# A change to a kernel

A Trainium2 kernel in raw Bass. Each change is traced through the code before it is run; then its result is given, and at the end why.

## The inputs

From the reference program:

~~~python
D_MODEL = 1024
BATCH = 1
SEQ = 512
DEPTH = 2
CHUNK = 64
Q_BLOCK = 128
N_MIXERS = 2
N_MLA_LAYERS = (DEPTH + 1) // 2
N_GDN_LAYERS = DEPTH // 2
MLA_HEADS = D_MODEL // 128
MLA_NOPE = 128
MLA_ROPE = 64
MLA_V = 128
MLA_Q_LORA = 3 * D_MODEL // 8
MLA_KV_LORA = D_MODEL // 4
ROPE_THETA = 10000.0
GDN_HEADS = D_MODEL // 128
GDN_DK = 128
GDN_DV = 128
GDN_CONV = 4
D_FF = 4 * D_MODEL
NORM_EPS = 1e-6
MAX_POS_OFFSET = 65536
kernel_name = 'hybrid_mla_gdn_sandwich_adaln'
~~~

The reference program's inputs, by name, type and shape:

~~~text
x: float32 [1, 512, 1024]
c: float32 [1, 1024]
positions: int32 [1, 512]
ada_w: float32 [2, 1024, 6144]
ada_b: float32 [2, 6144]
sandwich_g: float32 [2, 4, 1024]
mla_w_in: float32 [1, 1024, 704]
mla_q_norm_g: float32 [1, 384]
mla_kv_norm_g: float32 [1, 256]
mla_w_uq: float32 [1, 384, 1536]
mla_w_ukv: float32 [1, 256, 2048]
mla_w_o: float32 [1, 1024, 1024]
gdn_w_in: float32 [1, 1024, 4112]
gdn_conv_w: float32 [1, 4, 3072]
gdn_a_log: float32 [1, 8]
gdn_dt_bias: float32 [1, 8]
gdn_out_norm_g: float32 [1, 128]
gdn_w_o: float32 [1, 1024, 1024]
ffn_w1: float32 [2, 1024, 4096]
ffn_w2: float32 [2, 4096, 1024]
~~~

## The kernel

This version passes the check below. Parts that the changes do not touch are left out, as marked.

~~~python
from contextlib import ExitStack
import numpy as np
import concourse.bass as bass
from concourse import mybir
F32 = mybir.dt.float32
F32R = mybir.dt.float32r
I32 = mybir.dt.int32
ALU = mybir.AluOpType
ACT = mybir.ActivationFunctionType
AX = mybir.AxisListType
P = 128
D = 1024
SEQ = 512
KD = D // P
TT = SEQ // P
# ... lines 16 to 22 left out
KQ = Q_LORA // P
KKV = KV_LORA // P
# ... lines 25 to 28 left out
QKV_W = 3 * D
# ... lines 30 to 40 left out
def constants():
# ... lines 42 to 45 left out
    for l in range(LEVELS):
        m = 1 << l
        block = np.arange(P // 2)[None, :] // m
        out[:, C_MASK + l * P // 2:C_MASK + (l + 1) * P // 2] = (j // (2 * m) == block) & (j // m % 2 == 1)
# ... lines 50 to 61 left out
def build(nc, a, out):
# ... lines 63 to 67 left out
    with root:
        sems = {}
        def sem(name):
            if name not in sems:
                sems[name] = root.enter_context(nc.semaphore(name))
            return sems[name]
        def sb(stack, name, shape, dt=F32, side="left"):
            return stack.enter_context(nc.sbuf_tensor(name, shape, dt, side=side))
        bank = [root.enter_context(nc.psum_tensor(f"bank{i}", [P, 512], F32)) for i in range(8)]
        sum_bank, mod_bank = bank[6], bank[7]
# ... lines 78 to 84 left out
        ones = sb(root, "ones", [P, P])
        coef = sb(root, "coef", [P, 2, 6 * KD])
        sq = [sb(root, f"sq{i}", [P, SEQ]) for i in range(2)]
# ... lines 88 to 92 left out
        def load_weights(sp, n, src, g=0):
# ... lines 94 to 96 left out
            for part in src if isinstance(src, list) else [src]:
                k, cols = part.shape[1:]
                dst = w_raw[n % 2][:, 0:size[n]].rearrange("p (k n) -> p k n", k=k)[:, :, at:at + cols]
                sp.dma_start(dst, part).then_inc(w_loaded[n % 2], 16)
# ... lines 101 to 110 left out
        def product(pe, ps, s_hi, s_lo, m_hi, m_lo, first, last):
            pe.matmul(ps, s_lo, m_hi, start=first, stop=False)
            pe.matmul(ps, s_hi, m_lo, start=False, stop=False)
            return pe.matmul(ps, s_hi, m_hi, start=False, stop=last)
# ... lines 115 to 119 left out
        def src_of(n):
# ... lines 121 to 135 left out
            if n < N_GWO:
                kind = (n - N_GDN) // 4
                at = 256 * ((n - N_GDN) % 4) + (D, 0, 2 * D, QKV_W + 2 * HEADS)[kind]
# ... lines 139 to 160 left out
        def load_ada(sp, m, g=0):
# ... lines 162 to 164 left out
            slot = ada_slot(m)
# ... lines 166 to 169 left out
            src = a["ada_w"][layer].rearrange("(k p) n -> p k n", p=P)[
                :, :, bass.ds(256 * (m - 24 * layer) + 2048 * g, 256)]
            sp.dma_start(ada_slots[slot], src).then_inc(ada_loaded[slot], 16)
        def ada_slot(m):
            return m if m < 6 else m % 2
        def ada_direct(pe, m):
            pe.wait_ge(ada_loaded[m], 16)
            for i in range(2):
                for k in range(KD):
                    last = pe.matmul(mod_bank[:, 2 * m + i:2 * m + i + 1], ada_slots[ada_slot(m)][:, k, P * i:P * i + P],
                                     c_act[:, k:k + 1], start=k == 0, stop=k == KD - 1)
            last.then_inc(ada_direct_done, 1)
        def first_multiply(dve, d):
# ... lines 183 to 185 left out
            for k in range(1, KD):
                dve.wait_ge(ada_step, KD * d + k)
                dve.scalar_tensor_tensor(acc, ada_slots[ada_slot(m)][:, k], c_act[:, k:k + 1], acc,
                                         ALU.mult, ALU.add).then_inc(ada_step, 1)
        def first_reduce(pe, d):
            m = ADA_SHARED[d]
            pe.wait_ge(ada_step, KD * (d + 1))
            for i in range(2):
                last = pe.matmul(mod_bank[:, 2 * m + i:2 * m + i + 1], first_acc[d][:, P * i:P * i + P], ones[:, 0:1],
                                 start=True, stop=True)
            last.then_inc(ada_reduced, 1)
        def ada_first_finish(dve):
            dve.wait_ge(ada_reduced, len(ADA_SHARED))
            dve.wait_ge(ada_direct_done, N_DIRECT)
            dve.tensor_tensor(coef[:, 0, 0:2 * ADA_FIRST], mod_bank[:, 0:2 * ADA_FIRST],
                              vec[:, V_ADAB:V_ADAB + 2 * ADA_FIRST], ALU.add).then_inc(ada_done, ADA_FIRST)
        def ada_multiply(dve, m, g=0):
# ... lines 203 to 206 left out
            for k in range(1, KD):
                dve.wait_ge(ada_step, KD * (m - N_DIRECT) + k + KD * 8 * g)
                dve.scalar_tensor_tensor(acc, ada_raw[m % 2][:, k], c_act[:, k:k + 1], acc,
                                         ALU.mult, ALU.add).then_inc(ada_step, 1)
        def ada_reduce(pe, m, g=0):
            pe.wait_ge(ada_step, KD * (m + 1 - N_DIRECT) + KD * 8 * g)
            pe.wait_ge(ada_done, m + 8 * g)
            for i in range(2):
                last = pe.matmul(mod_bank[:, i:i + 1], ada_acc[m % 2][:, P * i:P * i + P], ones[:, 0:1],
                                 start=True, stop=True)
            last.then_inc(ada_reduced, 1)
        def ada_finish(dve, m, g=0):
            dve.wait_ge(ada_reduced, m + 1 - N_DIRECT + 8 * g)
            dve.tensor_tensor(coef[:].rearrange("p l c -> p (l c)")[:, bass.ds(2 * m + 16 * g, 2)], mod_bank[:, 0:2],
                              vec[:, bass.ds(V_ADAB + 2 * m + 16 * g, 2)], ALU.add).then_inc(ada_done, 1)
# ... lines 222 to 225 left out
        def square_tiles(act, src, n, name, b=0):
            for k in range(n):
                if k >= 2:
                    act.wait_ge(sem(name + "_summed"), n * b + k - 1)
                act.activation(sq[k % 2][:], src[:, k], ACT.Square).then_inc(sem(name + "_squared"), 1)
        def sum_tiles(pe, n, name, b=0, ps=None):
            for k in range(n):
                sum_tile(pe, k, n, name, b, ps or sum_bank)
        def sum_tile(pe, k, n, name, b, ps):
            pe.wait_ge(sem(name + "_squared"), n * b + k + 1)
            for t in range(TT):
                last = pe.matmul(ps[:, t:t + 1], sq[k % 2][:, P * t:P * t + P], ones[:, 0:1],
                                 start=k == 0 and t == 0, stop=k == n - 1, skip_group_check=True)
            last.then_inc(sem(name + "_summed"), 1)
        def root_of_mean(act, n, name, scale, b=0, ps=None):
            ps = ps or sum_bank
            act.wait_ge(sem(name + "_summed"), n * (b + 1))
            act.activation(rms_tok[:, 0:TT], ps[:, 0:TT], ACT.Sqrt, bias=bias_t[:, 0:1], scale=scale).then_inc(sem(name + "_root"), 1)
# ... lines 244 to 246 left out
        def spread(pe, name, b=0, ps=None):
            ps = ps or sum_bank
            pe.wait_ge(sem(name + "_inv"), b + 1)
            for t in range(TT):
                last = pe.matmul(ps[:, P * t:P * t + P], rms_tok[:, TT + t:TT + t + 1].to_broadcast([P, P]), ident,
# ... lines 252 to 254 left out
        def scale_h(dve, b, inv_rms, hf, xr, h_hi, h_lo):
            for k in range(KD):
# ... lines 257 to 259 left out
                if k >= 1:
                    rest_h(dve, b, k - 1, hf, h_hi, h_lo)
            rest_h(dve, b, KD - 1, hf, h_hi, h_lo)
        def rest_h(dve, b, k, hf, h_hi, h_lo):
            dve.wait_ge(h_hi_ready, KD * b + k + 1)
            dve.tensor_tensor(h_lo[:, k], hf[k % 2][:], h_hi[:, k].bitcast(F32), ALU.subtract).then_inc(h_lo_ready, 1)
        def modulate_h(act, b, l, s, hf, xr, h_hi):
            fac, shift = section(l, s + 1), section(l, s)
            for k in range(KD):
                act.wait_ge(xr_ready, KD * b + k + 1)
                if k >= 2:
                    act.wait_ge(h_lo_ready, KD * b + k - 1)
                act.activation(hf[k % 2][:], xr[k % 2][:], ACT.Identity, bias=shift[:, k:k + 1],
                               scale=fac[:, k:k + 1]).then_inc(hf_ready, 1)
# ... lines 274 to 321 stand in the diff
            g_fac = section(l, s)
            dve.tensor_tensor(g_fac, g_fac, gain(l, 1 if s == 2 else 3), ALU.mult).then_inc(factors_ready, 1)
            if nxt:
                nl, ns = nxt
                dve.scalar_tensor_tensor(section(nl, ns + 1), section(nl, ns + 1), 1.0,
                                         gain(nl, 0 if ns == 0 else 2), ALU.add, ALU.mult).then_inc(factors_ready, 1)
            dve.wait_ge(factors_ready, 1 + 2 * b + (2 if nxt else 1))
            inverse_of_root(dve, "edge_y", b)
            dve.wait_ge(sem("edge_y_spread"), b + 1)
            for k in range(KD + 1):
                if k < KD:
                    if k >= 2:
                        dve.wait_ge(x_new, KD * b + k - 1)
                    dve.scalar_tensor_tensor(xr[k % 2][:], y[:, k], g_fac[:, k:k + 1], sum_bank[:],
                                             ALU.mult, ALU.mult).then_inc(yr_ready, 1)
                if k:
                    dve.wait_ge(yr_ready, KD * b + k)
                    dve.tensor_tensor(x[:, k - 1], x[:, k - 1], xr[(k - 1) % 2][:], ALU.add).then_inc(x_new, 1)
            dve.wait_ge(x_new, KD * (b + 1))
            if nxt:
# ... lines 342 to 344 left out
                inverse_of_root(dve, "edge_x", b)
                dve.wait_ge(sem("edge_x_spread"), b + 1)
                scale_h(dve, b + 1, mod_bank, hf, xr, h_hi, h_lo)
# ... lines 348 to 370 left out
        hf = [y[:, i] for i in range(2)]
# ... lines 372 to 375 left out
        def rope_dve(dve, ps, dst, base, done):
            t0, t1 = rope_t[0][:], rope_t[1][:]
            for b in range(4):
                lo, hi = 32 * b, 32 * (b ^ 1)
                dve.tensor_copy(t1[lo:lo + 32, :], ps[hi:hi + 32, :]).then_inc(done, 1)
            dve.tensor_tensor(t0, ps, cos_t[:], ALU.mult).then_inc(done, 1)
# ... lines 382 to 384 left out
            dve.tensor_tensor(dst, t0, t1, ALU.add).then_inc(done, 1)
            dve.wait_ge(done, base + 7)
        with nc.Block() as block:
            @block.sync
            def _(sp):
                sp.dma_start(const[:], a["const"]).then_inc(const_in, 16)
                for dst, src in ((v1[0:96, :], a["ada_b"].rearrange("l (k p) -> (l k) p", p=P)),
                                 (v1[96:104, :], a["c"].rearrange("b (k p) -> (b k) p", p=P)),
                                 (v1[104:107, :], a["mla_q_norm_g"].rearrange("b (k p) -> (b k) p", p=P)),
                                 (v1[107:109, :], a["mla_kv_norm_g"].rearrange("b (k p) -> (b k) p", p=P)),
                                 (v1[109:110, :], a["gdn_out_norm_g"]),
                                 (v2, a["sandwich_g"].rearrange("l s (k p) -> (l s k) p", p=P)),
                                 (v3, a["gdn_conv_w"].rearrange("b j (k p) -> (b j k) p", p=P))):
                    sp.dma_start(dst, src).then_inc(vec_in, 16)
                sp.dma_start(x_tok, a["x"][0].rearrange("(t p) d -> p t d", p=P)).then_inc(x_in, 16)
                sp.dma_start(pos_i, a["positions"].to_broadcast([P, SEQ])).then_inc(pos_in, 16)
                for m in range(ADA_FIRST - 1):
                    load_ada(sp, m)
                load_weights(sp, 0, src_of(0))
                load_ada(sp, ADA_FIRST - 1)
                load_weights(sp, 1, src_of(1))
                load_ada(sp, ADA_FIRST)
                load_ada(sp, ADA_FIRST + 1)
                for n in range(N_IN, N_UQ):
                    load_weights(sp, n + 2, src_of(n + 2))
                    load_ada(sp, n + 10)
            @block.gpsimd
            def _(pool):
                pool.memset(ones[:], 1.0).then_inc(ones_set, 1)
            @block.tensor
            def _(pe):
# ... lines 416 to 422 left out
                for k in range(KD + 2):
# ... lines 424 to 429 left out
                    if k >= 2:
                        sum_tile(pe, k - 2, KD, "first_x", 0, sum_bank)
# ... lines 432 to 448 left out
                for n in range(N_IN + 1, N_UQ):
                    pe.wait_ge(w_lo_ready, n + 1)
                    hi, lo = w_views(n, KD)
                    for i in range(2):
# ... lines 453 to 456 left out
                        ps = bank[t % 4 if t < KQ + KKV else 4]
                        for k in range(KD):
                            last = product(pe, ps[:], cols[0][:, k], cols[1][:, k], h_hi[:, k], h_lo[:, k],
                                           k == 0, k == KD - 1)
                        last.then_inc(tile_done, 1)
                        for v in (0, 1) if t == 2 else (t - 1,):
                            if v < KQ:
                                sum_tile(pe, v, KQ, "cq", 0, sum_bank)
                            else:
                                sum_tile(pe, v - KQ, KKV, "ckv", 0, bank[5])
# ... lines 467 to 471 left out
            @block.scalar
            def _(act):
# ... lines 474 to 477 left out
                for k in range(KD):
# ... lines 479 to 483 left out
                    act.activation(sq[k % 2][:], x[:, k], ACT.Square).then_inc(sem("first_x_squared"), 1)
                act.wait_ge(sem("eps_set"), 2)
                root_of_mean(act, KD, "first_x", 1 / D)
# ... lines 487 to 491 left out
                modulate_h(act, 0, 0, 0, hf, xr, h_hi)
                round_weights(act, 1)
                act.wait_ge(sin_done, 2)
                for n in range(N_IN, N_UQ):
                    for t in range(2 * n, min(2 * n + 2, KQ + KKV)):
# ... lines 497 to 499 left out
                        slot = sq[t % 2 if t < KQ else (t - KQ) % 2]
                        act.activation(slot[:], bank[t % 4][:], ACT.Square).then_inc(
# ... lines 502 to 505 left out
                root_of_mean(act, KQ, "cq", 1 / Q_LORA)
                act.wait_ge(sem("cq_inv"), 1)
                root_of_mean(act, KKV, "ckv", 1 / KV_LORA, 0, bank[5])
# ... lines 509 to 511 left out
            @block.vector
            def _(dve):
# ... lines 514 to 527 left out
                step(dve.tensor_scalar(turns, ang, 1 / two_pi, 12582912.0, ALU.mult, ALU.add), 3)
                step(dve.tensor_scalar(turns, turns, -12582912.0, None, ALU.add), 4)
                for n, part in ((5, p1), (6, p2)):
                    step(dve.scalar_tensor_tensor(ang, turns, -part, ang, ALU.mult, ALU.add), n)
                step(dve.scalar_tensor_tensor(ang, turns, -p3, ang, ALU.mult, ALU.add), 7)
                step(dve.tensor_scalar(wrap, ang, np.pi / 2, None, ALU.add), 8)
                for n, r in ((9, ang), (13, wrap)):
                    step(dve.tensor_scalar(turns, r, 1 / two_pi, 12582912.0, ALU.mult, ALU.add), n)
                    step(dve.tensor_scalar(turns, turns, -12582912.0, None, ALU.add), n + 1)
                    step(dve.scalar_tensor_tensor(r, turns, -two_pi, r, ALU.mult, ALU.add), n + 2)
# ... lines 538 to 548 left out
                dve.scalar_tensor_tensor(section(0, 1), section(0, 1), 1.0, gain(0, 0), ALU.add,
                                         ALU.mult).then_inc(factors_ready, 1)
                dve.wait_ge(sem("first_x_spread"), 1)
                scale_h(dve, 0, sum_bank, hf, xr, h_hi, h_lo)
# ... lines 553 to 559 left out
                for name, at, n in (("cq", 0, KQ), ("ckv", KQ, KKV)):
# ... lines 561 to 567 left out
                    for k in range(at, at + n):
                        g = vec[:, V_QN + k:V_QN + k + 1]
                        inv_rms = sum_bank if name == "cq" else bank[5]
# ... lines 571 to 582 left out
        with nc.Block() as block:
# ... lines 584 to 587 left out
            @block.sync
            def _(sp):
                for n in range(N_UQ, N_WO):
                    load_weights(sp, n + 2, src_of(n + 2))
                    if n in ADA_UP:
                        load_ada(sp, ADA_UP[n] + 2)
            @block.tensor
            def _(pe):
                for n in range(N_UQ, N_WO):
# ... lines 597 to 613 left out
                    else:
                        hi, lo = (v.rearrange("p k (h c) -> p k h c", h=4) for v in w_views(n, KKV))
                        for i in range(8):
                            pe.wait_ge(up_copied, copies_before(n, i) - 3)
                            for k in range(KKV):
                                ps = up_bank(n, i)[:]
                                kv = KQ + k
                                if i < 4:
                                    last = product(pe, ps, hi[:, k, i, 0:NOPE], lo[:, k, i, 0:NOPE], low_hi[:, kv],
                                                   low_lo[:, kv], k == 0, k == KKV - 1)
                                else:
                                    tok = slice(P * (i - 4), P * (i - 3))
                                    last = product(pe, ps, low_hi[:, kv, tok], low_lo[:, kv, tok], hi[:, k, :, NOPE:],
# ... lines 627 to 630 left out
            @block.scalar
            def _(act):
                for n in range(N_UQ, N_WO):
                    round_weights(act, n + 1)
                    for i in range(2 if n < N_UKV else 8):
                        act.wait_ge(tile_done, tiles_to[n] + i + 1)
                        if n < N_UKV:
                            dst = q_nope[:, 2 * (n - N_UQ) + i]
                        elif i < 4:
                            dst = k_nope[:, 4 * (n - N_UKV) + i]
                        else:
                            dst = v_tok[:, i - 4, 512 * (n - N_UKV):512 * (n - N_UKV + 1)]
                        act.activation(dst, up_bank(n, i)[:], ACT.Copy).then_inc(up_copied, 1)
            @block.vector
            def _(dve):
                rope_dve(dve, bank[4][:], k_rope[:], 0, krope_step)
                for n in range(N_UQ, N_WO):
                    rest_weights(dve, n + 1)
                    if n in ADA_UP:
                        ada_multiply(dve, ADA_UP[n])
                    if n < N_UKV:
                        dve.wait_ge(tile_done, tiles_to[n] + 3)
                        rope_dve(dve, up_bank(n, 2)[:], q_rope[:, n - N_UQ], 7 * (n - N_UQ), qrope_step)
                    if n in ADA_UP:
                        ada_finish(dve, ADA_UP[n])
# ... lines 656 to 660 left out
        with ExitStack() as st, nc.Block() as block:
# ... lines 662 to 671 left out
            @block.tensor
            def _(pe):
                def scores(i):
# ... lines 675 to 678 left out
                    ps, keys, qs = into[:, 0:P * (b + 1)], slice(0, P * (b + 1)), slice(P * b, P * b + P)
                    r = ROPE * (h % 2)
                    pe.matmul(ps, q_nope[:, h, qs], k_nope[:, h, keys], start=True, stop=False)
                    pe.matmul(ps, q_rope[r:r + ROPE, h // 2, qs], k_rope[r:r + ROPE, keys], start=False, stop=True)
                    pe.matmul(into[:, P * b:P * b + P], const[0:1, C_EARLY:C_EARLY + P],
                              const[0:1, C_LATE:C_LATE + P], start=False, stop=True,
                              skip_group_check=True).then_inc(scores_ready, 1)
# ... lines 686 to 709 left out
            @block.vector
            def _(dve):
# ... lines 712 to 744 left out
            @block.scalar
            def _(act):
                def round_head(h):
                    act.wait_ge(valued, TT * (h + 1))
                    act.activation(o_hi[:, h], bank[4 + h % 2][:], ACT.Copy).then_inc(o_rounded, 1)
                for i in range(N):
                    s, b = stat[i % 4], items[i][1]
                    act.wait_ge(bias_ready, i + 1)
                    if i >= 3:
                        act.wait_ge(turned, i - 2)
                    act.activation(prob[i % 3][:, 0:P * (b + 1)], score_bank[i % 3][:, 0:P * (b + 1)], ACT.Exp,
                                   bias=s[:, 1:2], scale=ATT_SCALE, accum_out=s[:, 2:3]).then_inc(exp_done, 1)
                    if i >= 9 and i % TT == 1:
                        round_head((i - 9) // TT)
                for h in range((N - 10) // TT + 1, HEADS):
                    round_head(h)
# ... lines 761 to 763 left out
        def out_projection_parts(name, n0, s_hi, s_lo, ada_at, edge, s_ready=None):
            copied = sem(name + "_copied")
            def op_sp(sp, start=0):
                for n in range(n0 + start, n0 + 4):
                    load_weights(sp, n + 2, src_of(n + 2))
                    for m in ada_at[n - n0]:
                        if m + 2 < 48:
                            load_ada(sp, m + 2)
            def op_pe(pe):
                for n in range(n0, n0 + 4):
                    pe.wait_ge(w_lo_ready, n + 1)
                    hi, lo = w_views(n, KD)
                    if n == n0 and s_ready:
                        for k in range(KD):
                            pe.wait_ge(s_ready, k + 1)
                            for i in range(2):
                                last = product(pe, bank[i][:], hi[:, k, P * i:P * i + P], lo[:, k, P * i:P * i + P],
# ... lines 781 to 786 stand in the diff
                            pe.wait_ge(copied, t - 3)
                        for k in range(KD):
# ... lines 789 to 800 stand in the diff
                    for i in range(2):
                        t = 2 * (n - n0) + i
                        act.wait_ge(tile_done, tiles_to[n0] + t + 1)
                        square_y(act, edge, t, bank[t % 4][:])
                        act.activation(y[:, t], bank[t % 4][:], ACT.Copy).then_inc(copied, 1)
            def op_dve(dve):
                for n in range(n0, n0 + 4):
                    rest_weights(dve, n + 1)
                    for m in ada_at[n - n0]:
# ... lines 810 to 818 stand in the diff
                    op_sp(sp)
# ... lines 820 to 828 stand in the diff
                @block.vector
                def _(dve):
                    op_dve(dve)
        out_projection("mla_o", N_WO, o_hi, o_lo, ADA_OUT, 0)
        o_stack.close()
        def mlp(name, l, n0, f_hi, f_lo, with_ada):
            edge = 2 * l
# ... lines 836 to 839 left out
            usq = [sb(u_stack, f"{name}_usq{i}", [P, SEQ], side="right") for i in range(2)]
# ... lines 841 to 849 left out
            def has_ada(j, final):
                return with_ada and (j < 4 or not final)
            with nc.Block() as block:
                @block.sync
                def _(sp):
                    def body(g, final):
                        for j in range(8):
                            if not final:
                                jj = (j + 2) % 8
                                load_weights(sp, n0 + j + 2, ffn_src(l, jj, g + (j + 2) // 8), g)
                            elif n0 + 24 + j + 2 < N_END:
                                load_weights(sp, n0 + 24 + j + 2, src_of(n0 + 24 + j + 2))
                            if has_ada(j + 2 if final else j, final):
                                load_ada(sp, ADA_MLP + j + 2, g)
                    groups(sp, body)
                @block.tensor
                def _(pe):
                    edge_pe(pe, edge, True)
                    def body(g, final):
                        for j in range(8):
                            n = n0 + j
                            pe.wait_ge(w_lo_ready, n + 1 + 8 * g)
                            hi, lo = w_views(n, KD)
                            if j == 0:
                                for k in range(KD):
                                    pe.wait_ge(h_lo_ready, KD * (edge + 1) + k + 1)
                                    for i in range(2):
                                        last = product(pe, bank[i][:], hi[:, k, P * i:P * i + P],
                                                       lo[:, k, P * i:P * i + P], f_hi[:, k], f_lo[:, k],
                                                       k == 0, k == KD - 1)
                                        if k == KD - 1:
                                            last.then_inc(tile_done, 1)
                            for i in range(2 if j else 0):
                                t = 2 * j + i
                                if j < 4:
                                    if t >= 4:
                                        pe.wait_ge(relu_done, u0 + t - 3 + 8 * g)
                                    ps, m_hi, m_lo = bank[t % 4][:], f_hi, f_lo
                                else:
                                    pe.wait_ge(y_added, y0 + t - 7 + 8 * g)
                                    ps, m_hi, m_lo = bank[4 + t % 2][:], u_hi, u_lo
                                for k in range(KD):
                                    if t == 8:
                                        pe.wait_ge(u_rest, u0 + k + 1 + 8 * g)
# ... lines 894 to 899 stand in the diff
                                ada_reduce(pe, ADA_MLP + 7, g)
# ... lines 901 to 910 stand in the diff
                    def body(g, final):
                        for j in range(8):
                            for i in range(2 if j < 4 else 0):
                                t = 2 * j + i
                                act.wait_ge(tile_done, t0 + t + 1 + 16 * g)
                                if t >= 2:
                                    act.wait_ge(u_rest, u0 + t - 1 + 8 * g)
                                act.activation(relu[t % 2][:], bank[t % 4][:], ACT.Relu).then_inc(relu_done, 1)
                                act.wait_ge(relu_done, u0 + t + 1 + 8 * g)
                                act.activation(u_hi[:, t], relu[t % 2][:], ACT.Square).then_inc(u_rounded, 1)
                            for t in range(2 * j - 8, 2 * j - 6) if final and j >= 4 else ():
                                act.wait_ge(y_added, y0 + 2 + 24 + t + 1)
                                square_y(act, edge + 1, t, y[:, t])
                            if not final or (j < 7 and n0 + 24 + j + 2 < N_END):
                                round_weights(act, n0 + j + 2, g)
                    groups(act, body)
                @block.vector
                def _(dve):
                    if l:
                        dve.wait_ge(x_back, 16)
                    edge_dve(dve, edge, (l, 2), (l, 3), usq, relu, f_hi, f_lo, n0 + 1)
                    def body(g, final):
                        for j in range(8):
                            if has_ada(j, final):
                                ada_multiply(dve, ADA_MLP + j, g)
                            if j < 4:
                                for i in range(2):
                                    t = 2 * j + i
                                    dve.wait_ge(relu_done, u0 + t + 1 + 8 * g)
                                    dve.tensor_tensor(usq[t % 2][:], relu[t % 2][:], relu[t % 2][:],
# ... lines 941 to 943 left out
                                    dve.tensor_tensor(u_lo[:, t], usq[t % 2][:], u_hi[:, t].bitcast(F32),
                                                      ALU.subtract).then_inc(u_rest, 1)
                                    if j and i == 0 and has_ada(j - 1, final):
                                        ada_finish(dve, ADA_MLP + j - 1, g)
                            else:
                                for i in range(2):
# ... lines 950 to 952 left out
                                    dve.tensor_tensor(y[:, t - 8], y[:, t - 8], bank[4 + t % 2][:],
                                                      ALU.add).then_inc(y_added, 1)
                                    if i == 0 and has_ada(j - 1, final):
                                        ada_finish(dve, ADA_MLP + j - 1, g)
                            if j == 7 and has_ada(7, final):
                                ada_finish(dve, ADA_MLP + 7, g)
                            if not final or (j < 7 and n0 + 24 + j + 2 < N_END):
# ... lines 960 to 965 left out
        GROUP = HEADS // 2
# ... lines 967 to 978 left out
        def gdn(h_hi, h_lo):
# ... lines 980 to 994 left out
            hf, xr = [lt[:, i] for i in range(2)], [lt[:, 2 + i] for i in range(2)]
# ... lines 996 to 1015 left out
            z_done, ks_ready, r_ready, vn_ready, vn_copied = (
                sem("scan_" + v) for v in ("z_done", "ks", "r", "vn", "vn_copied"))
            o_ready, up_ready, state_ready, o_squared, o_kept, o_summed, oz_ready = (
                sem("scan_" + v) for v in ("o", "up", "state", "o_squared", "o_kept", "o_summed", "oz"))
# ... lines 1020 to 1026 stand in the diff
            def group_of(v, g):
                return v[:, :, GROUP * g:GROUP * g + GROUP]
            def conv_dst(T):
                return kt[:, T] if T < FIRST_Q else q[:, T - FIRST_Q] if T < FIRST_V else v_conv[:, T % 2]
            def conv_tap(T, j):
# ... lines 1032 to 1035 left out
            with nc.Block() as block:
                @block.sync
                def _(sp):
                    sp.dma_start(w_ba, rows(a["gdn_w_in"][0], KD)[:, :, QKV_W:QKV_W + 2 * HEADS]).then_inc(gate_in, 16)
                    for i, name in enumerate(("gdn_a_log", "gdn_dt_bias")):
                        sp.dma_start(head_in[:, i], a[name].to_broadcast([P, HEADS])).then_inc(gate_in, 16)
                    for n in (n0, n0 + 1):
                        load_weights(sp, n + 2, src_of(n + 2))
                    sp.wait_ge(x_new, 2 * KD)
                    sp.dma_start(x_kept, x[:].rearrange("p k t -> p (k t)")).then_inc(x_out, 16)
                    for T in range(1, 2 * 16 - 2):
                        h = T + 1 - V_AT
                        if 0 <= h < HEADS - 1:
                            sp.wait_ge(v_scaled, h + 1)
                            sp.dma_start(v_kept[h], v_conv[:, h % 2]).then_inc(v_out[h % 2], 16)
                        if T % 2 and n0 + (T + 3) // 2 < N_GWO:
                            n = n0 + (T + 3) // 2
                            load_weights(sp, n + 2, src_of(n + 2))
                        if T == 25:
                            for h in range(HEADS - 1):
                                sp.wait_ge(w_ready, UNITS * 6 + h // 2 + 1)
                                sp.wait_ge(v_out[h % 2], 16 * (h // 2 + 1))
                                sp.dma_start(vb[:, h], v_kept[h]).then_inc(v_back[h // GROUP], 16)
                    load_weights(sp, N_GWO + 2, src_of(N_GWO + 2))
                    sp.wait_ge(x_out, 16)
                    sp.wait_ge(ks_ready, 6)
                    sp.dma_start(x[:].rearrange("p k t -> p (k t)"), x_kept).then_inc(x_back, 16)
                    op_sp(sp, 1)
                @block.tensor
                def _(pe):
# ... lines 1066 to 1078 left out
                    def sum_of(T):
# ... lines 1080 to 1082 left out
                        for t in range(TT):
                            at = 32 * (T // 8) + HEADS * t + T % 8
                            last = pe.matmul(norm_bank[:, at:at + 1], sq[T % 2][:, P * t:P * t + P], ones[:, 0:1],
# ... lines 1086 to 1209 left out
                    def sum_outputs(t, g):
# ... lines 1211 to 1213 left out
                        for i, h in enumerate(heads_of(g)):
                            at = HEADS * t + h
                            last = pe.matmul(norm_bank[:, at:at + 1], sq[g][:, P * i:P * i + P], ones[:, 0:1],
# ... lines 1217 to 1228 left out
                    for T in range(2, SCAN_AT):
                        if 0 <= T - 3 < FIRST_V:
                            sum_of(T - 3)
                        if T == 6:
                            pe.wait_ge(gate_step, 12)
                            pe.matmul(bank[3][:, 0:32], const[:, C_TRI:C_TRI + P], flat32(g_[:]), start=True, stop=True)
                            pe.matmul(bank[3][:, 32:64], ones[:], flat32(g_[:]), start=True, stop=True).then_inc(gate_pe, 1)
# ... lines 1236 to 1305 left out
                            pe.wait_ge(on_scaled, h - 2)
                        for t in range(TT):
                            last = pe.transpose(bank[4 + h % 3][:, P * t:P * t + P],
                                                o_rms[:, t, h:h + 1].to_broadcast([P, P]), ident)
                        last.then_inc(on_rows, 1)
# ... lines 1311 to 1317 stand in the diff
                    pool.wait_ge(gate_act, 9)
                    for h in range(HEADS):
                        pool.tensor_copy(tiles4(inv[:, h]), over_tiles(ident)).then_inc(inv_set, 1)
                    for h in range(HEADS):
                        d = tiles4(work[:, h % 2])
                        pool.wait_ge(diff, h + 1)
                        pool.affine_select(d, d, pattern=[[0, TT], [1, P]], compare_op=ALU.is_ge, fill=MASKED, base=0,
                                           channel_multiplier=-1).then_inc(masked, 1)
                        pool.wait_ge(gram_exp, 2 * h + 1)
                        pool.wait_ge(gram, 2 * h + 2)
                        pool.tensor_tensor(q[:, h], q[:, h], work[:, 2 + h % 2], ALU.mult).then_inc(q_decayed, 1)
                    pool.wait_ge(gram_out, 2 * HEADS)
                    pool.wait_ge(q_decayed, HEADS)
                    for b in range(2):
                        pool.memset(work[:, 2 * b:2 * b + 2], 0.0).then_inc(work_zero, 1)
                    for l in range(1, 7):
                        for b in range(2):
                            pool.wait_ge(step_ready, UNITS * (l - 1) + 2 + b + 1)
                            w = halves(work[:, 2 * b:2 * b + 2].rearrange("p i c -> p (i c)"), l, 1)
                            pool.memset(w, 0.0).then_inc(work_zero, 1)
                    for h in range(HEADS):
                        pool.wait_ge(z_done, h + 1)
# ... lines 1340 to 1346 stand in the diff
                        act.wait_ge(tile_done, tile0 + T + 1)
                        if T >= FIRST_V + 2:
                            act.wait_ge(v_out[T % 2], 16 * ((T - FIRST_V) // 2))
                        act.activation(conv_dst(T), bank[T % 2][:], ACT.Identity, scale=conv_tap(T, CONV - 1)).then_inc(
                            conv_first, 1)
# ... lines 1352 to 1354 left out
                    def square(T):
# ... lines 1356 to 1358 left out
                        act.activation(sq[T % 2][:], conv_dst(T), ACT.Square).then_inc(head_squared, 1)
# ... lines 1360 to 1379 left out
                    edge_act(act, 1, (1, 0), hf, xr, h_hi, n0 + 1, round_ba)
# ... lines 1381 to 1417 left out
                    def square_outputs(t, g):
# ... lines 1419 to 1421 left out
                        act.activation(sq[g][:], o_bank[g][:], ACT.Square).then_inc(o_squared, 1)
# ... lines 1423 to 1448 left out
                    op_act(act)
                @block.vector
                def _(dve):
# ... lines 1452 to 1457 left out
                    def convolve(T):
                        dve.wait_ge(conv_first, T + 1)
                        dst, ps = conv_dst(T), bank[T % 2]
                        for j in range(1, CONV):
                            if j > 1:
                                dve.wait_ge(conv_step, 3 * T + j - 1)
                            dve.scalar_tensor_tensor(dst[:, j:], ps[:, 0:SEQ - j], conv_tap(T, CONV - 1 - j), dst[:, j:],
                                                     ALU.mult, ALU.add).then_inc(conv_step, 1)
                    def key_squares(g):
                        dve.wait_ge(head_summed, GROUP * (g + 1))
                        ps = norm_bank[:, 0:32].rearrange("p (t h) -> p t h", h=HEADS)
                        dve.tensor_scalar(group_of(key_sq, g), group_of(ps, g), EPS, None, ALU.add).then_inc(norm_dve, 1)
                    def key_scales(g):
                        dve.wait_ge(norm_act, 2 * g + 2)
                        dve.wait_ge(gate_act, 9)
                        dve.scalar_tensor_tensor(group_of(g_key, g), group_of(key_ln, g), 0.5, group_of(g_cum, g),
                                                 ALU.mult, ALU.add).then_inc(norm_dve, 1)
# ... lines 1475 to 1514 left out
                    def add_steps(l, u):
                        dve.wait_ge(step_ready, UNITS * l + u + 1)
                        if l < 6:
                            part = halves(inv[:, 2 * u:2 * u + 2].rearrange("p i c -> p (i c)"), l, 0)
                            dve.tensor_tensor(part, part, packed(step_bank[:], l), ALU.add)
                        part = halves(inv_t[:, 2 * u:2 * u + 2].rearrange("p i c -> p (i c)"), l, 1)
                        dve.tensor_tensor(part, part, packed(step_t_bank[:], l), ALU.add).then_inc(stepped, 1)
                    edge_dve(dve, 1, (0, 5), (1, 0), hf, xr, h_hi, h_lo, n0 + 1, rest_ba)
                    for T in range(FIRST_Z + 1):
# ... lines 1524 to 1526 left out
                        if T == 2:
                            dve.wait_ge(gate_act, 3)
                            bias = head_in[:, 1:2].to_broadcast([P, TT, HEADS])
                            step(dve.tensor_tensor(t_, ba[:, :, HEADS:], bias, ALU.add), 2)
# ... lines 1531 to 1556 left out
                        if T == 3:
                            dve.wait_ge(gate_act, 5)
                            step(dve.tensor_scalar(u_, e_, 1.0, None, ALU.add), 5)
                            step(dve.scalar_tensor_tensor(e_, u_, -1.0, e_, ALU.add, ALU.subtract), 6)
                        if T == 4:
# ... lines 1562 to 1565 left out
                            step(dve.tensor_tensor(t_, t_, ln_, ALU.add), 10)
# ... lines 1567 to 1576 left out
                        if T == 18:
                            dve.wait_ge(head_summed, FIRST_V)
                            dve.tensor_scalar(flat32(q_eps[:]), norm_bank[:, 32:64], P * EPS, P * EPS * EPS, ALU.mult,
                                              ALU.add).then_inc(norm_dve, 1)
# ... lines 1581 to 1583 left out
                    def residual(t, g):
# ... lines 1585 to 1587 left out
                        for i, h in enumerate(heads_of(g)):
                            last = dve.scalar_tensor_tensor(work[:, g, P * i:P * i + P], ks_bank[:, P * i:P * i + P],
                                                            e_g[:, t, h:h + 1], vb[:, h, P * t:P * t + P], ALU.mult, ALU.add)
                        last.then_inc(r_ready, 1)
                    def next_state(t, g):
# ... lines 1593 to 1597 left out
                        for i, h in enumerate(heads_of(g)):
                            last = dve.scalar_tensor_tensor(state[:, h], state[:, h], e_end[:, t, h:h + 1],
                                                            up_bank_[:, P * i:P * i + P], ALU.mult, ALU.add)
# ... lines 1601 to 1610 left out
                    for g in range(2):
                        dve.wait_ge(o_squared, 6 + g + 1)
                        dve.wait_ge(z_done, HEADS)
                        part = (slice(None), slice(GROUP * g, GROUP * g + GROUP), slice(P * (TT - 1), SEQ))
                        dve.scalar_tensor_tensor(vb[part], tiles4(o_bank[g][:]), vec[:, V_ON:V_ON + 1], z[part],
                                                 ALU.mult, ALU.mult).then_inc(o_kept, 1)
                    dve.wait_ge(o_summed, 2 * TT)
                    dve.scalar_tensor_tensor(flat32(o_rms[:]), norm_bank[:, 0:32], 1 / P, flat32(q_eps[:]), ALU.mult,
                                             ALU.add).then_inc(on_mean, 1)
# ... lines 1620 to 1633 left out
                    op_dve(dve)
# ... lines 1635 to 1648 left out
        with ExitStack() as st, nc.Block() as block:
            xr = [sb(st, f"xr{i}_last", [P, SEQ]) for i in range(2)]
            o_tok = sb(st, "o_tok", [P, TT, D])
            back, back_copied, stored = sem("back"), sem("back_copied"), sem("stored")
            out_bank = [bank[0], bank[1], bank[2], bank[3], bank[4], bank[5], bank[7], bank[0]]
            @block.tensor
            def _(pe):
                edge_pe(pe, 3, False)
                for k in range(KD):
                    pe.wait_ge(x_new, KD * 3 + k + 1)
                    for t in range(TT):
                        i = TT * (k // 4) + t
                        if i == 7 and k == 4:
                            pe.wait_ge(back_copied, 1)
                        last = pe.transpose(out_bank[i][:, P * (k % 4):P * (k % 4) + P], x[:, k, P * t:P * t + P], ident)
                        if k % 4 == 3:
                            last.then_inc(back, 1)
            @block.scalar
            def _(act):
                edge_act(act, 3, False, None, None, None)
                for i in range(2 * TT):
                    act.wait_ge(back, i + 1)
                    act.activation(o_tok[:, i % TT, 512 * (i // TT):512 * (i // TT) + 512], out_bank[i][:],
                                   ACT.Copy).then_inc(back_copied, 1)
            @block.vector
            def _(dve):
                edge_dve(dve, 3, (1, 5), False, None, xr, None, None)
            @block.sync
            def _(sp):
                for i in range(2 * TT):
                    t, cols = i % TT, slice(512 * (i // TT), 512 * (i // TT) + 512)
                    sp.wait_ge(back_copied, i + 1)
                    sp.dma_start(out[0, P * t:P * t + P, cols], o_tok[:, t, cols]).then_inc(stored, 16)
                sp.wait_ge(stored, 16 * 2 * TT)
# ... lines 1683 to 1685 left out
def make(nc, inputs):
# ... lines 1687 to 1691 left out
    out = nc.dram_tensor("out_x", (1, SEQ, D), F32, kind="ExternalOutput").ap()
# ... lines 1693 to 1701 left out
~~~

## The check

Each version is built for the chip and then run in the instruction-level simulator with its race detector on. The run must end, and the outputs must be finite and agree with the reference within bounds. A version can fail by a data race, a semaphore race, a deadlock, NaN or inf, wrong values, a read of memory that it has not written, or a refusal by the build. The simulator fills memory that was never written with NaN and refuses most reads of bytes that still belong to an earlier tile. The race detector takes semaphore waits and drains, with what follows from them, as order. Queue order serves between TensorE's matmuls and transposes, except in the row-tile case below; on another engine it does not order a compute instruction's write after an earlier compute instruction's read, whatever the distance. It also counts as data races, when nothing orders them, two engines on one PSUM bank and 32-partition quadrant, reads included; two matmuls from different row tiles of one tiling mode into one bank and quadrant; and two Pool instructions in which different Q7 cores both read or both write the same 16 partitions, the cores being counted from each operand's start partition. A wait on an engine's compute instruction covers its earlier compute instructions. Most reads of SBUF or PSUM bytes last written under another tensor's name are refused, padding included.

## Change 1, to the kernel above

~~~diff
--- before.py
+++ after.py
@@ -274,48 +274,28 @@
                 act.wait_ge(hf_ready, KD * b + k + 1)
                 act.activation(h_hi[:, k], hf[k % 2][:], ACT.Copy).then_inc(h_hi_ready, 1)
         yr_ready, x_new, factors_ready = sem("yr_ready"), sem("x_new"), sem("factors_ready")
-        ADDS = KD - 2
         def square_y(act, b, t, src):
             if t >= 2:
-                act.wait_ge(sem("edge_y_added"), ADDS * b + t - 1)
-            act.activation(sq[min(t, 1)][:], src, ACT.Square).then_inc(sem("edge_y_squared"), 1)
-        def add_squares(pool, name, b, slots):
-            for k in range(1, KD - 1):
-                pool.wait_ge(sem(name + "_squared"), KD * b + k + 1)
-                if k >= 2:
-                    pool.wait_ge(sem(name + "_added"), ADDS * b + k - 1)
-                pool.tensor_tensor(sq[0][:], sq[0][:], slots[(k - 1) % len(slots)][:], ALU.add).then_inc(sem(name + "_added"), 1)
-        def sum_added(pe, name, b, ps):
-            for part in range(2):
-                if part == 0:
-                    pe.wait_ge(sem(name + "_added"), ADDS * (b + 1))
-                else:
-                    pe.wait_ge(sem(name + "_squared"), KD * (b + 1))
-                for t in range(TT):
-                    last = pe.matmul(ps[:, t:t + 1], sq[part][:, P * t:P * t + P], ones[:, 0:1],
-                                     start=part == 0 and t == 0, stop=part == 1, skip_group_check=True)
-            last.then_inc(sem(name + "_summed"), 1)
+                act.wait_ge(sem("edge_y_summed"), KD * b + t - 1)
+            act.activation(sq[t % 2][:], src, ACT.Square).then_inc(sem("edge_y_squared"), 1)
         def edge_pe(pe, b, nxt):
-            sum_added(pe, "edge_y", b, sum_bank)
+            sum_tile(pe, KD - 1, KD, "edge_y", b, sum_bank)
             spread(pe, "edge_y", b)
             if nxt:
-                sum_added(pe, "edge_x", b, mod_bank)
+                sum_tiles(pe, KD, "edge_x", b, mod_bank)
                 spread(pe, "edge_x", b, mod_bank)
-        def edge_pool(pool, b, hf):
-            add_squares(pool, "edge_x", b, (sq[1], hf[0]))
         def edge_act(act, b, nxt, hf, xr, h_hi, n_round=None, beside=None):
-            root_of_mean(act, 1, "edge_y", 1 / D, b)
+            root_of_mean(act, KD, "edge_y", 1 / D, b)
             if nxt:
                 round_weights(act, n_round)
                 if beside:
                     beside()
                 for k in range(KD):
                     act.wait_ge(x_new, KD * b + k + 1)
-                    if k >= 3:
-                        act.wait_ge(sem("edge_x_added"), ADDS * b + k - 2)
-                    slot = sq[0] if k == 0 else (sq[1], hf[0])[(k - 1) % 2]
-                    act.activation(slot[:], x[:, k], ACT.Square).then_inc(sem("edge_x_squared"), 1)
-                root_of_mean(act, 1, "edge_x", 1 / D, b, mod_bank)
+                    if k >= 2:
+                        act.wait_ge(sem("edge_x_summed"), KD * b + k - 1)
+                    act.activation(sq[k % 2][:], x[:, k], ACT.Square).then_inc(sem("edge_x_squared"), 1)
+                root_of_mean(act, KD, "edge_x", 1 / D, b, mod_bank)
                 modulate_h(act, b + 1, *nxt, hf, xr, h_hi)
         def edge_dve(dve, b, gate, nxt, hf, xr, h_hi, h_lo, n_round=None, beside=None):
             l, s = gate
@@ -781,6 +761,7 @@
                                                s_hi[:, k], s_lo[:, k], k == 0, k == KD - 1)
                                 if k == KD - 1:
                                     last.then_inc(tile_done, 1)
+                        sum_tile(pe, 0, KD, "edge_y", edge, sum_bank)
                     for i in range(0 if n == n0 and s_ready else 2):
                         t = 2 * (n - n0) + i
                         if t >= 4:
@@ -789,12 +770,12 @@
                             last = product(pe, bank[t % 4][:], hi[:, k, P * i:P * i + P], lo[:, k, P * i:P * i + P],
                                            s_hi[:, k], s_lo[:, k], k == 0, k == KD - 1)
                         last.then_inc(tile_done, 1)
+                        if t:
+                            sum_tile(pe, t - 1, KD, "edge_y", edge, sum_bank)
                         for m in ada_at[n - n0 - 1] if i == 0 and n > n0 else ():
                             ada_reduce(pe, m)
                 for m in ada_at[3]:
                     ada_reduce(pe, m)
-            def op_pool(pool):
-                add_squares(pool, "edge_y", edge, (sq[1],))
             def op_act(act):
                 for n in range(n0, n0 + 4):
                     round_weights(act, n + 1)
@@ -810,9 +791,9 @@
                         ada_multiply(dve, m)
                     for m in ada_at[n - n0]:
                         ada_finish(dve, m)
-            return op_sp, op_pe, op_pool, op_act, op_dve
+            return op_sp, op_pe, op_act, op_dve
         def out_projection(name, n0, s_hi, s_lo, ada_at, edge):
-            op_sp, op_pe, op_pool, op_act, op_dve = out_projection_parts(name, n0, s_hi, s_lo, ada_at, edge)
+            op_sp, op_pe, op_act, op_dve = out_projection_parts(name, n0, s_hi, s_lo, ada_at, edge)
             with nc.Block() as block:
                 @block.sync
                 def _(sp):
@@ -820,9 +801,6 @@
                 @block.tensor
                 def _(pe):
                     op_pe(pe)
-                @block.gpsimd
-                def _(pool):
-                    op_pool(pool)
                 @block.scalar
                 def _(act):
                     op_act(act)
@@ -894,6 +872,8 @@
                                     last = product(pe, ps, hi[:, k, P * i:P * i + P], lo[:, k, P * i:P * i + P],
                                                    m_hi[:, k], m_lo[:, k], k == 0, k == KD - 1)
                                 last.then_inc(tile_done, 1)
+                                if final and t > KD:
+                                    sum_tile(pe, t - KD - 1, KD, "edge_y", edge + 1, sum_bank)
                                 if i == 0 and has_ada(j - 1, final):
                                     ada_reduce(pe, ADA_MLP + j - 1, g)
                             if j == 7 and has_ada(7, final):
@@ -901,10 +881,9 @@
                     groups(pe, body)
                 @block.gpsimd
                 def _(pool):
-                    edge_pool(pool, edge, usq)
+                    pool.wait_ge(yr_ready, KD * (edge + 1))
                     for i in range(2):
                         pool.memset(y[:, 4 * i:4 * i + 4], 0.0).then_inc(y_added, 1)
-                    add_squares(pool, "edge_y", edge + 1, (sq[1],))
                 @block.scalar
                 def _(act):
                     edge_act(act, edge, (l, 3), usq, relu, f_hi, n0 + 1)
@@ -1020,7 +999,7 @@
             on_mean, on_root, on_inv, on_rows, on_scaled, on_hi, on_rest = (
                 sem("on_" + v) for v in ("mean", "root", "inv", "rows", "scaled", "hi", "rest"))
             n0, tile0 = N_GDN, tiles_to[N_GDN]
-            op_sp, op_pe, op_pool, op_act, op_dve = out_projection_parts(
+            op_sp, op_pe, op_act, op_dve = out_projection_parts(
                 "gdn_o", N_GWO, o_hi, o_lo, [[]] * 4, 2, on_rest)
             def flat32(v):
                 return v.rearrange("p t h -> p (t h)")
@@ -1311,7 +1290,6 @@
                     op_pe(pe)
                 @block.gpsimd
                 def _(pool):
-                    edge_pool(pool, 1, hf)
                     for h in range(HEADS):
                         pool.tensor_copy(tiles4(inv_t[:, h]), over_tiles(ident)).then_inc(inv_set, 1)
                     pool.wait_ge(gate_step, 15)
@@ -1340,7 +1318,6 @@
                         pool.wait_ge(o_kept, 4 + h // GROUP + 1)
                         part = slice(0, P * (TT - 1))
                         pool.tensor_tensor(vb[:, h, part], vb[:, h, part], z[:, h, part], ALU.mult).then_inc(oz_ready, 1)
-                    op_pool(pool)
                 @block.scalar
                 def _(act):
                     def first_tap(T):
~~~

### Trace

1. Hunks in order.
 - Edge helpers: `add_squares`, `sum_added`, `edge_pool` and `ADDS` go. `square_y` and `edge_act` use `sq[t % 2]` / `sq[k % 2]` and wait on `edge_y_summed` / `edge_x_summed`. `edge_pe` sums on TensorE into `sum_bank` (bank 6) and `mod_bank` (bank 7). `root_of_mean` takes n = KD.
 - `op_pe`: `sum_tile(0)` after the `s_ready` k loop, and `sum_tile(t - 1)` after each later product.
 - `op_pool` goes, with its block, its tuple entry and its unpacking.
 - mlp `tensor`: `sum_tile(t - KD - 1)` when `final and t > KD`.
 - mlp `gpsimd`: a wait `yr_ready >= KD * (edge + 1)` replaces `edge_pool`; the trailing `add_squares` goes.
 - gdn: tuple, `edge_pool` and `op_pool` go.

2. Are all eight tiles summed once per edge? In `out_projection` for mla (`s_ready` None), t=0 adds none, t=1 sums tile 0, t=4 sums tile 3, t=7 sums tile 6, and `edge_pe` sums tile 7. In gdn, t=0 and t=1 are made in the k loop, the added line sums tile 0, then t=2 sums tile 1 and t=7 sums tile 6; `edge_pe(2)` in the second mlp adds tile 7. In mlp final, t=9 sums tile 0, t=12 sums tile 3, t=15 sums tile 6, and the following `edge_pe` adds tile 7. Every edge gives 8 increments, matching `act.wait_ge(sem(name + "_summed"), n * (b + 1))` at 8, 16, 24 and 32. edge_x has b=0,1,2, contiguous.

3. Are the `sq` slots reused safely? `square_y` at t=2, b=0 waits summed >= 1, which is tile 0's read of `sq[0]`. At t=5 it waits >= 4, which is tile 3 in `sq[1]`; at t=7, >= 6, tile 5. edge_x k=0 and k=1 write both slots with no summed wait, but `root_of_mean` on the same queue first waited for edge_y_summed at 8(b+1), so tiles 6 and 7 are read. In gdn, t=0 and t=1 follow `sum_outputs` reads of `sq[g]`; ScalarE waits `tile_done` from later matmuls, and a wait covers earlier TensorE instructions. Modulation squares nothing. The slots close.

4. Can TensorE and ScalarE block each other in the projection? At mla n=n0, TensorE finishes product 1 and waits squared 1. ScalarE does `round_weights(n0+1)`, waits tile_done for t=0 and squares it. For t=2 ScalarE needs summed 1, given after product 1. For t=3 it needs summed 2, given by `sum_tile(1)` after product 2, whose squared 2 came from the preceding n. For t=7 it needs summed 6: `sum_tile(5)` after product 6. No cycle appears among these. The body of `round_weights` is left out; its slot release logically belongs to an earlier matrix, and neither a later sum nor a later square supplies that release.

5. Does VectorE add a cycle? `ada_finish` for matrix n waits on the reduce in iteration n+1, i=0, now behind `sum_tile(t-1)`. That sum needs a square from ScalarE's iteration n, whose tile_done precedes it. `rest_weights(dve, n + 1)` already ran before the finish, so TensorE can enter n+1. Closed.

6. mlp final. At t=9 TensorE issues product 9 with its tile_done, then waits for square 0. VectorE adds y[0] from t=8, ScalarE's wait `y0 + 2 + 24 + 0 + 1` passes, and square 0 lands. VectorE's `ada_finish` at j=4 needs the reduce after product 8, where t=8 > 8 is false, so no sum stands ahead of it. At t=10, `sum_tile(1)` needs y[1], produced from t=9. At t=11, `sum_tile(2)` needs square 2, whose own wait is summed >= 1 within the edge, given at t=9. ScalarE reaches it after its j=4 rounding, which wants matrix j=4 consumed; t=9 did that. At t=15, `sum_tile(6)` needs y[6] from t=14 and summed 5 from t=13. No hang.

7. Is bank 6 free when the sums start? In mla projection, products use banks 0 to 3 and ada bank 7. In gdn, `pe.transpose(bank[4 + h % 3]...)` puts h=2 and h=5 in bank 6, which other engines then read. The new `sum_tile(0)` stands after the entire k loop, whose last wait is `s_ready` = `on_rest` at 8. The rest of head 7 depends on scaled heads, including head 5, and scaling is what reads those rows. The scaling lines are omitted, but the `on_scaled` wait protects the same banks; the chain closes as far as printed. In mlp, VectorE's `sum_bank[:]` reads precede `h_lo_ready`, awaited at j=0.

8. Is bank 7 free for edge_x, now written as soon as x tile 0 is ready? During x updates VectorE reads bank 6 only, while TensorE writes bank 7; different banks do not collide. Earlier ada readers belong to the previous block. `scale_h` reads bank 7 after the spread. Later ada reduces wait `ada_step`, raised by later VectorE work. Closed.

9. Are the accumulation flags right? `start=k == 0 and t == 0` clears bank 6 on all four quadrants (128 output rows), columns 1 to 3 then overwrite on clear bits, and k>0 accumulates. The Trainium skill's PSUM page states this. Intervening products start groups in other banks, so they clear nothing in bank 6. Each sum has stationary 128x128 and a one-column moving operand, fp32 SBUF to PSUM, as in `first_x`.

10. Which orderings left with the Pool work? In mlp the y memset must follow `dve.scalar_tensor_tensor(xr..., y[:, k]...)`. These raise `yr_ready` eight per edge; edge 0 waits 8 and edge 2 waits 24, the exact totals. `edge_y_added` and `edge_x_added` have no remaining waiter. No printed caller still unpacks five values.

11. In gdn Pool now begins at `pool.tensor_copy(tiles4(inv_t[:, h]), over_tiles(ident))` with no wait. Can `inv_t` overlap live data? hf and xr are excluded: the old Pool work ended before `modulate_h` wrote hf and read xr, so an overlap would have raced already. x is excluded too, since its DMA out waits x_new 16, which the old chain did not reach. An overlap with y would need the removed order. The declaration of `inv_t` is left out, so this stays open, with no printed evidence of aliasing.

12. Do `rms_tok` values stay ordered? edge_x's root waits eight sums, which follow the edge_y spread on TensorE; ScalarE also waited x_new, after VectorE's inverse. Closed.

13. Counts, banks, slots and waits all agree. The riskiest new access is `sum_tile(0)` into bank 6 in gdn, closed by `pe.wait_ge(s_ready, k + 1)` up to 8. The unwaited `inv_t` write is the residual risk, as a data race if it lay in y. The forecast is a pass.

Verdict before the run: it passes the check (chance of passing: 83 in 100).

### Result

The version passed the check. It also gave the right result on a Trainium2 chip.

## Why change 1 passed

A near version failed with a data race:

~~~text
RaceCondition: Single-core race (core 0)
READ(y) without proper synchronization with prior op WRITE(y) which is Pool instruction #6, but this READ is only synchronized with Pool instructions through #5.
Prior Instruction I-4394 :  PL Memset out=[dt.float32@y_set:[[4096, 128], [1, 2048]]] mode=Const constant=0  update:S[y_added]++1
[cut]
~~~

From that version to this one:

~~~diff
--- before.py
+++ after.py
@@ -882,4 +882,5 @@
                 @block.gpsimd
                 def _(pool):
+                    pool.wait_ge(yr_ready, KD * (edge + 1))
                     for i in range(2):
                         pool.memset(y[:, 4 * i:4 * i + 4], 0.0).then_inc(y_added, 1)
~~~

The most exposed access is Pool's clearing of `y` at the start of each MLP. `edge_dve` still multiplies `y[:, k]` by the gate in that block. The change removes `edge_pool`, whose waits on the edge_x squares followed `x_new` and so the reads of `y`. Without it, Pool has nothing to hold its two memsets back.

`pool.wait_ge(yr_ready, KD * (edge + 1))` keeps the kernel right. VectorE raises `yr_ready` once per read of a `y` tile, eight per edge, so the wait is for 8 at edge 0 and 24 at edge 2, after the last read.

The near version differs only by lacking this line. Its message names `PL Memset` on `y`, instruction I-4394, raising `y_added`, and a READ(y) synchronised with Pool only through #5. The reader is cut off; it is likely VectorE's gate multiply. The memset covers 2048 elements per partition, four tiles of 512. The deciding rule, from the check and the message, is that a read needs semaphore order against another engine's write. The new sums hold by their own counts: eight `_summed` increments per edge, with every slot reuse within an edge waiting on the sum two tiles back.

The trace in hindsight. Step 10 decided it: it asked what order left with the Pool work and gave the exact totals 8 and 24. Step 13 ranked `sum_tile(0)` into bank 6 as riskiest; the near run shows the memset of `y` was a real exposure too, already closed in step 10. The pass settles for the checker the open doubt of step 11, `inv_t` against `y`, and the left-out parts behind steps 4 and 7: the body of `round_weights` and the `on_scaled` lines. The chip run gave the right result. How the near version behaves on a chip is not run; zeros in place of `y` would be real harm if the memset came first.

To carry over. When helper work is removed from an engine's queue, list the waits that go with it and check what the next write there relied on; here the memset of `y` needed a wait whose count covers all eight reads of the edge.
